# A change to a kernel

A Trainium2 kernel in Tile. Each change is traced through the code before it is run; then its result is given, and at the end why.

## The inputs

From the reference program:

~~~python
D_MODEL = 2048
BATCH = 1
SEQ = 256
DEPTH = 2
N_MIXERS = 4
HEAD_DIM = 128
N_SB_HEADS = D_MODEL // HEAD_DIM
N_FOX_HEADS = D_MODEL // HEAD_DIM
SWA_HEAD_DIM = 64
N_SWA_HEADS = D_MODEL // SWA_HEAD_DIM
N_SWA_KV_HEADS = N_SWA_HEADS // 8
WINDOW = 128
MLA_HEADS = D_MODEL // 128
Q_LORA = D_MODEL // 4
KV_LORA = D_MODEL // 8
QK_NOPE = 128
QK_ROPE = 64
V_HEAD = 128
ROPE_THETA = 10000.0
MEM_LEN = 256
MEM_HEADS = 4
MEM_HEAD_DIM = 128
D_FF = ((8 * D_MODEL // 3 + 255) // 256) * 256
CONV_WIDTH = 3
NUM_BUCKETS = 32
MAX_DISTANCE = 128
Q_BLOCK = 128
EPS = 1e-6
SB_W = N_SB_HEADS * HEAD_DIM
FOX_W = N_FOX_HEADS * HEAD_DIM
SWA_W = N_SWA_HEADS * SWA_HEAD_DIM
SWA_KV_W = N_SWA_KV_HEADS * SWA_HEAD_DIM
MLA_W = MLA_HEADS * V_HEAD
MEM_W = MEM_HEADS * MEM_HEAD_DIM
kernel_name = 'hybrid_interleaved_sb_fox_swa_mla'
~~~

The reference program's inputs, by name, type and shape:

~~~text
x: float32 [1, 256, 2048]
mem: float32 [1, 256, 2048]
positions: int32 [1, 256]
rel_bias: float32 [32, 32]
attn_norm: float32 [2, 2048]
mem_norm: float32 [2, 2048]
w_mem_kv: float32 [2, 2048, 1024]
ffn_norm: float32 [2, 2048]
ffn_w_up: float32 [2, 2048, 11264]
ffn_conv_w: float32 [2, 3, 11264]
ffn_conv_b: float32 [2, 11264]
ffn_w_down: float32 [2, 5632, 2048]
final_norm: float32 [2048]
sb_w_in: float32 [1, 2048, 6656]
sb_w_out: float32 [1, 2560, 2048]
fox_w_in: float32 [1, 2048, 6672]
fox_b_f: float32 [1, 16]
fox_w_out: float32 [1, 2560, 2048]
swa_w_in: float32 [0, 2048, 3072]
swa_sinks: float32 [0, 32]
swa_w_out: float32 [0, 2560, 2048]
mla_w_in: float32 [0, 2048, 1344]
mla_q_norm: float32 [0, 512]
mla_w_uq: float32 [0, 512, 3072]
mla_kv_norm: float32 [0, 256]
mla_w_ukv: float32 [0, 256, 4096]
mla_w_out: float32 [0, 2560, 2048]
~~~

## The kernel

This version passes the check below. Parts that the changes do not touch are left out, as marked.

~~~python
from contextlib import ExitStack
import concourse.bass as bass
import concourse.tile as tile
from concourse import mybir
from concourse._compat import with_exitstack
F32 = mybir.dt.float32
F32R = mybir.dt.float32r
BF16 = mybir.dt.bfloat16
AF = mybir.ActivationFunctionType
ALU = mybir.AluOpType
AX = mybir.AxisListType
P = 128
T = 256
HD = 128
MH = 4
EPS = 1e-6
SCALE = HD ** -0.5
NEG = -1e30
CW = 1024
SPARE = 7
AHEAD = 2
SHIFT = 16
RAW = 7
def thirds(nf):
    a = (nf + 2) // 3
    b = (nf - a + 1) // 2
    return [a, b, nf - a - b]
class Nothing:
    def __getattr__(self, name):
        return self
    def __call__(self, *args, **kwargs):
        return self
    def __getitem__(self, key):
        return self
class Ordered:
    def __init__(self, tc, engine):
        self.tc, self.engine, self.last = tc, engine, None
    def __getattr__(self, name):
        op = getattr(self.engine, name)
        def issue(*args, **kwargs):
            r = op(*args, **kwargs)
            if self.last is not None:
                self.tc.add_manual_dep(r.ins, self.last,
                                       mybir.DependencyInfo(mybir.DependencyClass.NoSync,
                                                            mybir.DependencyReason.DATA), reason="order")
            self.last = r.ins.name
            return r
        return issue
class Late:
    def __init__(self, trunk, items, lo, hi):
        self.trunk, self.items, self.lo, self.hi = trunk, items, lo, hi
    def __len__(self):
        return self.hi - self.lo
    def __iter__(self):
        for i in range(self.lo, self.hi):
            self.trunk.need(self.items, i + 1)
            yield self.items[i]
class Trunk:
    def __init__(self, ctx, tc, a, out, chunks):
        self.a, self.out = a, out
        self.KT = a["xT"].shape[1]
        self.NH = a["wq0"].shape[0]
        self.NF = a["wg0"].shape[0]
        self.chunks, self.moving, self.dry = (*chunks, False) if chunks is not None else ([], set(), True)
        if self.dry:
            no = Nothing()
            self.sp = self.act = self.dve = self.pool = self.pe = no
            self.cp = self.rawp = self.wp = self.padp = self.bigp = self.slots = no
            self.pairp = self.vp = self.sm = self.rp = self.acc = self.zp = self.misc = no
        else:
            nc = tc.nc
            self.sp, self.act, self.dve, self.pool, self.pe = (
                Ordered(tc, e) for e in (nc.sync, nc.scalar, nc.vector, nc.gpsimd, nc.tensor))
            pool = lambda n, b, **k: ctx.enter_context(tc.tile_pool(name=n, bufs=b, **k))
            psum = dict(space=bass.MemoryType.PSUM)
            self.padp = pool("pad", 1)
            self.bigp = pool("big", 1)
            self.wp = pool("w", 1)
            self.slots = pool("slots", MH + max(self.NH, self.KT) + SPARE)
            self.vp = pool("v", 1)
            self.pairp = pool("pair", 3)
            self.rawp = pool("raw", RAW)
            self.cp = pool("const", 1)
            self.sm = pool("small", 2)
            self.rp = pool("rp", 2)
            self.acc = pool("acc", 4, **psum)
# ... lines 87 to 90 left out
        self.chunk = self.loaded = self.copied = 0
        self.raws, self.ws, self.subs = {}, {}, []
    def nm(self, s):
        self.n += 1
        return f"{s}_{self.n}"
    def slot(self, dt=F32R, n=2 * T):
        return self.slots.tile([P, 2 * T], dt, tag="slot", name=self.nm("s"))[:, :n]
    def pair(self, dt=F32):
        return self.pairp.tile([P, 2, 384], dt, tag="pair", name=self.nm("p"))
    def small(self, tag, shape):
        return self.sm.tile(shape, F32, tag=tag, name=self.nm(tag))
    def acc_bank(self):
        return self.acc.tile([P, 2 * T], F32, tag="acc", name=self.nm("acc"))
    def misc_bank(self):
        return self.misc.tile([P, 2 * T], F32, tag="misc", name=self.nm("misc"))
    def pair_bank(self):
        return self.zp.tile([P, 2, 2 * T], F32, tag="zp", name=self.nm("zp"))
    def load(self, name, shape):
        t = self.cp.tile(shape, F32, tag=name, name=name)
        self.act.dma_start(t, self.a[name])
        return t
    def filled(self, name, value, n=P):
        t = self.cp.tile([P, n], F32, tag=name, name=name)
        self.pool.memset(t, value)
        return t
    def triangle(self, name, dt, op, inside, outside, cm, step, blocks=(0,)):
        n = (blocks[-1] + 1) * P
        t = self.slot(F32, n)
        self.pool.memset(t, inside)
        for b in blocks:
            d = t[:, b * P:(b + 1) * P]
            self.pool.affine_select(out=d, in_=d, compare_op=op, fill=outside, base=0, pattern=[[step, P]],
                                    channel_multiplier=cm)
        r = self.cp.tile([P, n], dt, tag=name, name=name)
        self.dve.tensor_copy(r, t)
        return r
    def consts(self):
        self.gains = self.load("gains", [P, 7, self.KT])
        self.mhalf = self.filled("mhalf", -0.5, 2)
        warm = self.small("ms", [P, 2])
        self.act.copy(warm, self.mhalf)
        self.ones = self.filled("ones", 1.0)
        self.ident = self.filled("ident", 0.0)
        self.pool.affine_select(out=self.ident, in_=self.ident, compare_op=ALU.not_equal, fill=1.0, base=0,
                                pattern=[[-1, P]], channel_multiplier=1)
    def late_consts(self):
        cp = self.cp
        self.cw = self.load("convw", [P, 2, 3, 2 * self.NF])
        self.cb = self.load("convb", [P, 2, 2 * self.NF])
        self.bf = self.load("bf", [P, P])
        self.identb = cp.tile([P, P], BF16, tag="identb", name="identb")
        self.dve.tensor_copy(self.identb, self.ident)
        self.negones = cp.tile([P, P], F32R, tag="negones", name="negones")
        self.dve.tensor_scalar(out=self.negones, in0=self.ones, scalar1=-1.0, scalar2=None, op0=ALU.mult)
        yield
        self.negL = self.triangle("negL", F32R, ALU.is_ge, -1.0, 0.0, 1, -1)
        yield
        self.mcausal = self.triangle("mcausal", BF16, ALU.is_ge, 0.0, NEG, 1, -1, (0, 1))
        yield
        self.U = self.triangle("U", F32, ALU.is_ge, 1.0, 0.0, -1, 1)
        self.fsum = cp.tile([P, P], F32, tag="fsum", name="fsum")
        self.pool.memset(self.fsum, 0.0)
        for r in range(0, 6 * self.NH, self.NH):
            for i in range(2):
                d = self.fsum[:, r:r + self.NH]
                self.pool.affine_select(out=d, in_=d, compare_op=ALU.not_equal, fill=1.0, base=-i * self.NH,
                                        pattern=[[-1, self.NH]], channel_multiplier=1)
        yield 3
        heads, self.gate_rows = [], []
        for i, name in enumerate(("queries", "keys")):
            t = cp.tile([P, self.NH], F32, tag=name, name=name)
            self.pool.memset(t, 0.0)
            for b in (0, 32, 64):
                self.pool.affine_select(out=t, in_=t, compare_op=ALU.not_equal, fill=1.0, base=-b - i * self.NH,
                                        pattern=[[-1, self.NH]], channel_multiplier=1)
            heads.append(t)
        yield 2
        for t, name in zip(heads, ("in_queries", "in_keys")):
            r = cp.tile([P, 1], F32, tag=name, name=name)
            self.dve.tensor_reduce(out=r, in_=t, axis=AX.X, op=ALU.add)
            self.gate_rows.append(r)
        self.head_rows = cp.tile([P, self.NH], F32, tag="head_rows", name="head_rows")
        self.dve.tensor_tensor(out=self.head_rows, in0=heads[0], in1=heads[1], op=ALU.add)
    def spawn(self, gen, delay=-1):
        self.bg.append([0, gen])
        if delay < 0:
            self.step(self.bg[-1])
        else:
            self.bg[-1][0] = delay
    def step(self, job):
        try:
            job[0] += next(job[1]) or 0
        except StopIteration:
            self.bg.remove(job)
    def tick(self):
        for job in list(self.bg):
            if job[0] > 0:
                job[0] -= 1
            else:
                self.step(job)
        for sub in self.subs:
            sub()
        self.subs = []
    def need(self, res, n):
        while len(res) < n:
            self.tick()
    def drain(self):
        while self.bg:
            self.tick()
    def load_chunk(self, i, pieces=1):
        src = self.chunks[i]
        n = src.shape[-1]
        raw = self.rawp.tile([P, CW], F32, tag="raw", name=self.nm("raw"))[:, :n]
        for j in range(pieces):
            s = slice(j * n // pieces, (j + 1) * n // pieces)
            self.sp.dma_start(raw[:, s], src[:, s])
        self.raws[i] = raw
    def weight(self, name, i):
        return self.wp.tile([P, CW + (SHIFT if name == "wl" else 0)], F32R, tag=f"{name}{i % (AHEAD + 1)}",
                            name=self.nm(name))
    def shift(self, i):
        return 0 if i in self.moving else SHIFT
    def split_pieces(self, i, pieces):
        raw = self.raws.pop(i)
        n = raw.shape[-1]
        wh, wl = self.weight("wh", i)[:, :n], self.weight("wl", i)[:, self.shift(i):self.shift(i) + n]
        self.ws[i] = (wh, wl)
        for j in range(pieces):
            s = slice(j * n // pieces, (j + 1) * n // pieces)
            self.act.copy(wh[:, s], raw[:, s])
            yield lambda s=s: self.dve.tensor_tensor(out=wl[:, s], in0=raw[:, s], in1=wh[:, s].bitcast(F32),
                                                     op=ALU.subtract)
    def split_chunk(self, i):
        self.subs.extend(self.split_pieces(i, 1))
    def stream(self, src, moving=False):
        if self.dry:
            if moving:
                self.moving.add(len(self.chunks))
            self.chunks.append(src)
            return Nothing(), Nothing()
        i = self.chunk
        self.chunk += 1
        last = len(self.chunks)
        last_load = min(i + AHEAD + RAW, self.loaded + 2, last)
        while self.loaded < last_load:
            self.load_chunk(self.loaded)
            self.loaded += 1
        while self.copied < min(i + AHEAD + 1, last):
            self.split_chunk(self.copied)
            self.copied += 1
        return self.ws.pop(i)
    def mm(self, out, l, r, start=False, stop=False):
        self.pe.matmul(out, l, r, start=start, stop=stop, skip_group_check=True)
    def mm3(self, out, lh, ll, rh, rl, start, stop):
        self.mm(out, lh, rh, start, False)
        self.mm(out, lh, rl, False, False)
        self.mm(out, ll, rh, False, stop)
    def colmm(self, ps, w, c0, acts, start, stop):
        wh, wl = w
        for i, x in enumerate(acts):
            s = slice((c0 + i) * P, (c0 + i + 1) * P)
            last = stop and i == len(acts) - 1
            self.mm(ps, wh[:, s], x, start and i == 0, last)
            self.mm(ps[:, :T], wl[:, s], x[:, :T], False, last)
            if i % 4 == 3 or i == len(acts) - 1:
                self.tick()
    def col_job(self, src, acts):
        per = CW // P
        for c in range(0, len(acts), per):
            part = acts[c:c + per]
            w = self.stream(src[:, c * P:(c + len(part)) * P])
            if c == 0:
                ps = self.acc_bank()
            self.colmm(ps, w, 0, part, c == 0, c + per >= len(acts))
        return ps
    def row_job(self, src, acts, before=None):
        nch = src.shape[0]
        for c in range(nch):
            wh, wl = self.stream(src[c], True)
            if before:
                before(c + 2)
            if c == 0:
                pss = [self.acc_bank() for _ in range(2)]
            for i in range(2):
                x = acts[2 * c + i]
                s = slice(i * 512, (i + 1) * 512)
                first, last = c == i == 0, c == nch - 1 and i == 1
                if before:
                    for j, (at, w) in enumerate(((0, wh), (T, wh), (0, wl))):
                        for b in range(2):
                            self.mm(pss[b], x[:, at + b * P:at + (b + 1) * P], w[:, s], first and j == 0,
                                    last and j == 2)
                else:
                    for b in range(2):
                        self.mm3(pss[b], x[:, b * P:(b + 1) * P], x[:, T + b * P:T + (b + 1) * P],
                                 wh[:, s], wl[:, s], first, last)
                self.tick()
        return pss
    def high(self, dst, src):
        self.act.copy(dst, src)
    def low(self, dst, src, high):
        self.dve.tensor_tensor(out=dst, in0=src, in1=high.bitcast(F32), op=ALU.subtract)
    def gain_high(self, dst, x, g):
        self.act.activation(dst[:, :T], x, AF.Copy, scale=g)
    def gain_low(self, dst, x, g):
        self.dve.scalar_tensor_tensor(out=dst[:, T:], in0=x, scalar=g, in1=dst[:, :T].bitcast(F32),
                                      op0=ALU.mult, op1=ALU.subtract)
    def new_ssq(self):
        return [self.rp.tile([P, T], F32, tag="ssq", name=self.nm("ssq"), bufs=1)]
    def square(self, ssq, x, k):
        sq = ssq[0] if k == 0 else self.slot(F32, T)
        self.act.activation(sq, x, AF.Square)
        return sq
    def add_square(self, ssq, sq, k):
        if k > 0:
            self.pool.tensor_tensor(out=ssq[0], in0=ssq[0], in1=sq, op=ALU.add)
        if k == self.KT - 1:
            ssq.append(None)
    def row_squares(self, name, ssq, lead):
        n = self.KT * P // 512
        part = self.small("part", [P, 2, n])
        pieces = [(b, q) for b in range(2) for q in range(n)]
        raws = []
        for j in range(len(pieces) + lead):
            if j < len(pieces):
                b, q = pieces[j]
                raws.append(self.slot(F32))
                self.sp.dma_start(raws[-1], self.a[name][b][:, q * 512:(q + 1) * 512])
            if j >= lead:
                b, q = pieces[j - lead]
                raw = raws[j - lead]
                self.act.activation(raw, raw, AF.Square, accum_out=part[:, b, q:q + 1])
            if j < len(pieces) + lead - 1:
                yield
        total = self.small("total", [P, 2])
        self.dve.tensor_reduce(out=total, in_=part, axis=AX.X, op=ALU.add)
        ssq.append(total)
    def rnorm(self, ssq, res, scaled=False, rows=False):
        while len(ssq) < (1 if rows else 2):
            yield
        if rows:
            sums = ssq[0]
        else:
            if ssq[1] is None:
                yield 1
            ps = self.misc_bank()
            parts = [sq for sq in ssq if sq is not None]
            for i, sq in enumerate(parts):
                for b in range(2):
                    self.mm(ps[:, b:b + 1], sq[:, b * P:(b + 1) * P], self.ones[:, 0:1], i == b == 0,
                            i == len(parts) - 1)
            yield
            sums = ps[:, 0:2]
        ms = self.small("ms", [P, 2])
        self.dve.tensor_scalar(out=ms, in0=sums, scalar1=1.0 / (self.KT * P), scalar2=EPS,
                               op0=ALU.mult, op1=ALU.add)
        rcol = self.small("rcol", [P, 2])
        self.pool.tensor_tensor(out=rcol, in0=ms, in1=self.mhalf, op=ALU.pow)
        yield
        if res is not None:
            res.append(rcol)
            yield
        self.rB_ps = ps = self.misc_bank()
        for b in range(2):
            self.mm(ps[:, b * P:(b + 1) * P], rcol[:, b:b + 1].to_broadcast([P, P]), self.ident, b == 0, True)
        yield
        rB = self.rp.tile([P, T], F32, tag="rB", name=self.nm("rB"))
        self.act.copy(rB, ps[:, :T])
        got = [rB]
        if scaled:
            rBs = self.rp.tile([P, T], F32, tag="rBs", name=self.nm("rBs"), bufs=1)
            self.dve.tensor_scalar(out=rBs, in0=rB, scalar1=SCALE, scalar2=None, op0=ALU.mult)
            got.append(rBs)
        res.extend(got)
    def halves(self, ps, rB):
        t = self.slot(F32, T)
        self.act.copy(t, ps[:, T:])
        self.dve.tensor_tensor(out=t, in0=ps[:, :T], in1=t, op=ALU.add)
        self.dve.tensor_tensor(out=t, in0=t, in1=rB, op=ALU.mult)
        return t
    def scaled_split(self, dst, ps, res, i):
        while len(res) <= i:
            yield
        t = self.halves(ps, res[i])
        yield
        self.high(dst[:, :T], t)
        yield
        self.low(dst[:, T:], t, dst[:, :T])
    def row_split(self, dst, pss, res):
        while not res:
            yield
        rcol = res[0]
        for b in range(2):
            s = rcol[:, b:b + 1]
            self.act.activation(dst[:, b, 0], pss[b], AF.Copy, scale=s)
            yield
            self.dve.scalar_tensor_tensor(out=dst[:, b, 1], in0=pss[b], scalar=s, in1=dst[:, b, 0].bitcast(F32),
                                          op0=ALU.mult, op1=ALU.subtract)
    def tri_values(self, v, hs, a_h, a_l, os_):
        ps = self.misc_bank()
        for i in range(2):
            q = ps[:, i * T:(i + 1) * T]
            h, l = a_h[:, i], a_l[:, i]
            self.mm3(q, v[:, 0, 0, hs[i]], v[:, 0, 1, hs[i]], h[:, :T], l[:, :T], i == 0, True)
            self.mm3(q[:, P:], v[:, 1, 0, hs[i]], v[:, 1, 1, hs[i]], h[:, T:], l[:, T:], False, True)
        yield from self.outputs(ps, os_)
    def outputs(self, ps, os_):
        yield
        for i, o in enumerate(os_):
            self.high(o[:, :T], ps[:, i * T:(i + 1) * T])
        yield
        for i, o in enumerate(os_):
            self.low(o[:, T:], ps[:, i * T:(i + 1) * T], o[:, :T])
    def strict(self, t):
        for b in (0, 2):
            d = t[:, :, b * P:(b + 1) * P]
            self.pool.affine_select(out=d, in_=d, compare_op=ALU.is_gt, fill=0.0, base=0,
                                    pattern=[[0, 2], [1, P]], channel_multiplier=-1)
    def sb_pair(self, qs, ks, v, hs, os_):
        z = self.pair_bank()
        for i in range(2):
            q, k = qs[i], ks[i]
            self.mm3(z[:, i, :T], k[:, :P], k[:, T:T + P], q[:, :T], q[:, T:], True, True)
            self.mm3(z[:, i, T:384], k[:, P:T], k[:, T + P:], q[:, P:T], q[:, T + P:], False, True)
        zz = z[:, :, :384]
        yield
        sp = self.pair()
        self.act.activation(sp, zz, AF.Abs)
        yield
        self.act.activation(sp, sp, AF.Exp, scale=-1.0)
        yield
        self.act.activation(sp, sp, AF.Ln, bias=1.0)
        yield
        self.dve.scalar_tensor_tensor(out=sp, in0=zz, scalar=0.0, in1=sp, op0=ALU.max, op1=ALU.add)
        yield
        self.strict(sp)
        yield
        sh, sl = self.pair(F32R), self.pair(F32R)
        self.high(sh, sp)
        yield
        self.low(sl, sp, sh)
        yield 1
        for i in range(2):
            for s in (sh[:, i], sl[:, i]):
                self.mm(z[:, i, :384], self.negL, s, stop=True)
                self.mm(z[:, i, P:T], self.negones, s[:, T:], stop=True)
        yield
        w = self.pair()
        self.act.activation(w, zz, AF.Exp)
        yield
        self.strict(w)
# ... lines 442 to 446 left out
        yield
        yield from self.tri_values(v, hs, ah, al, os_)
    def softmax(self, s, w, parts):
        n = len(parts)
        nmx, den, rec = (self.small(t, [P, 4]) for t in ("nmx", "den", "rec"))
        for i, (h, c) in enumerate(parts):
            self.dve.tensor_reduce(out=nmx[:, i:i + 1], in_=s[:, h, c], axis=AX.X, op=ALU.max, negate=True)
        yield
        for i, (h, c) in enumerate(parts):
            self.act.activation(w[h][:, c], s[:, h, c], AF.Exp, bias=nmx[:, i:i + 1], accum_out=den[:, i:i + 1])
        yield
        self.dve.reciprocal(rec[:, :n], den[:, :n])
        for i, (h, c) in enumerate(parts):
            self.dve.tensor_scalar(out=w[h][:, c], in0=w[h][:, c], scalar1=rec[:, i:i + 1], scalar2=None,
                                   op0=ALU.mult)
        yield 1
    def fox_gates(self, xg, res):
        KT, NH = self.KT, self.NH
        n = KT * NH
        raw = self.slot(F32, n).rearrange("p (k h) -> p k h", h=NH)
        self.sp.dma_start(raw, self.a["wf"])
        while len(res) < 3:
            yield
        rcol = res[0]
        W = 2 * NH
        wfs = []
        for k in range(0, KT, 4):
            wf = self.slot()
            parts = wf.rearrange("p (k r a h) -> p k r a h", k=4, a=2, h=NH)
            src = raw[:, k:k + 4].unsqueeze(2).to_broadcast([P, 4, P // W, NH])
# ... lines 477 to 481 left out
        ps = self.misc_bank()
# ... lines 483 to 489 left out
        ps = self.misc_bank()
# ... lines 491 to 508 left out
        ps = self.misc_bank()
# ... lines 510 to 513 left out
        c, rest = self.slot(F32, T), self.slot(F32, T)
        self.act.copy(c, ps[:, :T])
        yield
        hi, mid = self.slot(BF16, T), self.slot(BF16, T)
        c3 = self.slot(BF16, T)
        self.dve.tensor_copy(hi, c)
        self.dve.tensor_tensor(out=rest, in0=c, in1=hi, op=ALU.subtract)
# ... lines 521 to 526 left out
        queries, keys = self.gate_rows
        neg = self.small("neg", [P, 1])
        self.dve.tensor_scalar(out=neg, in0=queries, scalar1=-1.0, scalar2=None, op0=ALU.mult)
        ck, cq = (self.cp.tile([P, T], BF16, tag=n, name=n) for n in ("ck", "cq"))
        self.dve.tensor_scalar(out=ck, in0=c3, scalar1=keys[:, 0:1], scalar2=queries[:, 0:1],
                               op0=ALU.mult, op1=ALU.add)
        self.dve.tensor_scalar(out=cq, in0=c3, scalar1=neg[:, 0:1], scalar2=keys[:, 0:1],
                               op0=ALU.mult, op1=ALU.add)
        self.gates = [ck, cq]
    def fox_pair(self, qs, ks, v, hs, os_, h0):
        while not self.gates:
            yield
        ck, cq = self.gates
        ch = self.slot(BF16).rearrange("p (i q) -> p i q", i=2)
        for i in range(2):
            self.dve.tensor_scalar(out=ch[:, i], in0=cq, scalar1=self.head_rows[:, h0 + i:h0 + i + 1], scalar2=None,
                                   op0=ALU.mult)
        yield
        s = self.pair_bank()
        q0, q1, d = slice(0, P), slice(P, T), slice(T, 384)
        for i in range(2):
            q, k, z = qs[i], ks[i], s[:, i]
            self.mm3(z[:, :T], q[:, q1], q[:, T + P:], k[:, :T], k[:, T:], True, True)
            self.mm3(z[:, d], q[:, q0], q[:, T:T + P], k[:, q0], k[:, T:T + P], False, True)
            self.mm(z[:, :T], ch[:, i, q1], ck, stop=True)
            self.mm(z[:, d], ch[:, i, q0], ck[:, q0], stop=True)
            self.mm(z[:, P:384], self.identb, self.mcausal, stop=True)
        yield
        w = self.pair()
        yield from self.softmax(s, [w[:, i] for i in range(2)],
                                [(i, c) for i in range(2) for c in (slice(0, T), d)])
        pt = self.pair_bank()
# ... lines 559 to 566 left out
        yield
        yield from self.tri_values(v, hs, ph, pl, os_)
    def mem_pair(self, qs, h0, os_):
        s = self.pair_bank()
        for i in range(2):
            q, k = qs[i], self.memk[h0 + i]
            for b in range(2):
                self.mm3(s[:, i, b * T:(b + 1) * T], q[:, b * P:(b + 1) * P], q[:, T + b * P:T + (b + 1) * P],
                         k[:, :T], k[:, T:], b == 0, True)
        yield
        w = [self.slot(F32) for _ in range(2)]
        yield from self.softmax(s, w, [(i, slice(b * T, (b + 1) * T)) for i in range(2) for b in range(2)])
        pt = self.pair_bank()
        for i in range(2):
# ... lines 581 to 584 left out
        yield
        ph, pl = [self.slot() for _ in range(2)], [self.slot() for _ in range(2)]
        for i in range(2):
            self.high(ph[i], pt[:, i])
# ... lines 589 to 591 left out
        yield
        ps = self.misc_bank()
        for i in range(2):
            hs = slice((h0 + i) * HD, (h0 + i + 1) * HD)
            for m in range(2):
                mt = slice(m * T, (m + 1) * T)
                self.mm3(ps[:, i * T:(i + 1) * T], self.memv[:, m, 0, hs], self.memv[:, m, 1, hs],
                         ph[i][:, mt], pl[i][:, mt], i == m == 0, m == 1)
        yield from self.outputs(ps, os_)
    def then(self, gen, done, items):
        yield from gen
        done.extend(items)
    def mem_load(self, l, xm):
        KT = self.KT
        raws = {}
        for k in range(0, KT + 4, 2):
            if k < KT:
                raws[k] = self.slot(F32)
                self.sp.dma_start(raws[k], self.a["memT"][:, k:k + 2, :].rearrange("p a t -> p (a t)"))
            if k < 4:
                yield 3
                continue
            for j in range(2):
                m = k - 4 + j
                src = raws[k - 4][:, j * T:(j + 1) * T]
                g = self.gains[:, 2 + l, m:m + 1]
                t = self.slot()
                self.gain_high(t, src, g)
                yield
                self.gain_low(t, src, g)
                xm.append(t)
            if l == 0:
                yield
    def mem_norm(self, ssq):
        res = []
        yield from self.rnorm(ssq, res, rows=True)
        self.mrcol = self.cp.tile([P, 2], F32, tag="mrcol", name="mrcol")
        self.mrB = self.cp.tile([P, T], F32, tag="mrB", name="mrB")
        yield
        self.dve.tensor_copy(self.mrcol, res[0])
        self.dve.tensor_copy(self.mrB, res[1])
        self.mres.extend([self.mrcol, self.mrB])
    def mem_kv(self, l, xm):
        a = self.a
        self.need(xm, self.KT)
        self.memk = []
        for h in range(MH):
            ps = self.col_job(a[f"wmk{l}"][h], xm)
            t = self.bigp.tile([P, 2 * T], F32R, tag=f"memk{h}", name=self.nm("memk"))
            self.spawn(self.scaled_split(t, ps, self.mres, 1))
            self.memk.append(t)
        pss = self.row_job(a[f"wmv{l}"], xm)
        self.memv = self.bigp.tile([P, 2, 2, 512], F32R, tag="memv", name=self.nm("memv"))
        self.spawn(self.row_split(self.memv, pss, self.mres))
    def mixer(self, l, ssq, before=None):
        a, xg = self.a, self.xg
        os_, om, xm, res = [], [], [], []
        self.spawn(self.rnorm(ssq, res, True, rows=bool(before)), 15 if before else 2)
        if before:
            self.spawn(self.row_squares("xR", ssq, 6), 1)
            mssq = []
            self.spawn(self.row_squares("memR", mssq, 6), 10)
            self.spawn(self.mem_norm(mssq), 26)
        self.spawn(self.mem_load(l, xm), 12 if before else 3)
        if l == 1:
            self.spawn(self.fox_gates(xg, res), 0)
        for g in range(self.NH // 4):
            pss = self.row_job(a[f"wv{l}"][g], xg, before if g == 0 else None)
            if before and g == 0:
                self.spawn(self.late_consts())
            v = self.vp.tile([P, 2, 2, 512], F32R, tag="v", name=self.nm("v"))
            self.spawn(self.row_split(v, pss, res))
            for p in range(2):
                qs, ks, hs, oo = [], [], [], []
                for i in range(2):
                    h = 4 * g + 2 * p + i
                    for name, dst, r in (("wq", qs, 2), ("wk", ks, 1)):
                        ps = self.col_job(a[f"{name}{l}"][h], xg)
                        dst.append(self.slot())
                        self.spawn(self.scaled_split(dst[-1], ps, res, r))
                    hs.append(slice((2 * p + i) * HD, (2 * p + i + 1) * HD))
                    oo.append(self.slot())
                os_.extend(oo)
                if l == 0:
                    self.spawn(self.sb_pair(qs, ks, v, hs, oo), 2)
                else:
                    self.spawn(self.fox_pair(qs, ks, v, hs, oo, 4 * g + 2 * p), 1)
            if g == 0:
                self.mem_kv(l, xm)
        for p in range(MH // 2):
            qs, oo = [], []
            for i in range(2):
                ps = self.col_job(a[f"wqm{l}"][2 * p + i], xg)
                qs.append(self.slot())
                self.spawn(self.scaled_split(qs[-1], ps, res, 2))
                oo.append(self.slot())
            self.spawn(self.then(self.mem_pair(qs, 2 * p, oo), om, oo), 4 if p else 5)
        return os_, om
    def project(self, parts, done):
        for n0 in range(0, self.KT, 4):
            pss = []
            for i, (src, per, acts) in enumerate(parts):
                last = i == len(parts) - 1
                for j in range(0, 4, per):
                    w = self.stream(src(n0 + j))
                    for m in range(per):
                        if i == 0:
                            pss.append(self.acc_bank())
                        self.colmm(pss[j + m], w, m * len(acts), acts, i == 0, last)
                        if last:
                            self.spawn(self.add_to_x(n0 + j + m, pss[j + m], done))
    def add_to_x(self, n, ps, done):
        x = self.x[:, n]
        for half in (ps[:, T:], ps[:, :T]):
            self.dve.tensor_tensor(out=x, in0=half, in1=x, op=ALU.add)
        if done:
            yield
            yield from done(n)
    def next_norm(self, g):
        ssq = self.new_ssq()
        def done(n):
            x, gain = self.x[:, n], self.gains[:, g, n:n + 1]
            self.gain_high(self.xg[n], x, gain)
            sq = self.square(ssq, x, n)
            yield
            self.gain_low(self.xg[n], x, gain)
            self.add_square(ssq, sq, n)
        return ssq, done
    def to_rows(self):
        n = self.KT * P // 512
        self.xr = [pool.tile([P, n, 512], F32, tag=tag, name=f"xr{tag}")
                   for pool, tag in ((self.bigp, "memv"), (self.vp, "v"))]
        self.gain_rows = []
        for g in range(n):
            t = self.bigp.tile([P, 512], F32, tag=f"memk{g}", name=f"gr{g}")
            self.sp.dma_start(t, self.a["gainR"][:, g * 512:(g + 1) * 512])
            self.gain_rows.append(t)
        for k in range(0, self.KT, 2):
            ps = self.misc_bank()
            for b in range(2):
                for j in range(2):
# ... lines 733 to 735 left out
            for b in range(2):
                self.act.copy(self.xr[b][:, k // 4, k % 4 * P:(k % 4 + 2) * P], ps[:, b * T:(b + 1) * T])
            yield 1
    def project_rows(self, src, n, hid, lo, last):
# ... lines 740 to 742 left out
        for g in range(ng):
            pss = None
            held = AHEAD + 1 if last and g == ng - 1 else 1
            for c0 in [*range(nch - held), nch - held]:
                ws = []
                for c in range(c0, nch if c0 == nch - held else c0 + 1):
                    w = self.stream(src[g][:, c * CW:min((c + 1) * CW, n * 512)], True)
                    ws.extend((w, c, i) for i in range(min(2, n - 2 * c)))
                if pss is None:
                    pss = [self.acc_bank() for _ in range(2)]
                steps = [((b,), t) for b in range(2) for t in ws] if len(ws) > 2 else [((0, 1), t) for t in ws]
                for bs, ((wh, wl), c, i) in steps:
                    self.need(hid, lo + 2 * c + i + 1)
                    x, s = hid[lo + 2 * c + i], slice(i * 512, (i + 1) * 512)
                    end = 2 * c + i == n - 1
                    for b in bs:
                        self.mm3(pss[b], x[:, b * P:(b + 1) * P], x[:, T + b * P:T + (b + 1) * P],
                                 wh[:, s], wl[:, s], c == i == 0, end)
                    if len(bs) > 1 or i:
                        self.tick()
                    if end:
                        for b in bs:
                            self.spawn(self.add_to_rows(b, g, pss[b], last))
    def add_to_rows(self, b, g, ps, last):
        x = self.xr[b][:, g]
        self.dve.tensor_tensor(out=x, in0=ps, in1=x, op=ALU.add)
        if not last:
            return
        if g < 3:
            yield
        self.act.activation(self.slot(F32), x, AF.Square, accum_out=self.parts[b][:, g:g + 1])
# ... lines 774 to 779 left out
    def final_start(self):
        n = self.KT * P // 512
        self.y = self.x.rearrange("p (b k) t -> p b (k t)", b=2)
        self.parts = [self.small(f"part{b}", [P, n]) for b in range(2)]
    def finish(self, b):
        total, ms, r = (self.small(f"{t}{b}", [P, 1]) for t in ("total", "ms", "r"))
        self.dve.tensor_reduce(out=total, in_=self.parts[b], axis=AX.X, op=ALU.add)
        self.dve.tensor_scalar(out=ms, in0=total, scalar1=1.0 / (self.KT * P), scalar2=EPS, op0=ALU.mult, op1=ALU.add)
        self.pool.tensor_tensor(out=r, in0=ms, in1=self.mhalf[:, 0:1], op=ALU.pow)
        for g, dma in ((2, self.act), (0, self.sp), (1, self.act), (3, self.sp)):
            y = self.y[:, b, g * 512:(g + 1) * 512]
            if g == 2:
                self.act.activation(y, y, AF.Copy, scale=r)
            else:
                self.dve.tensor_scalar(out=y, in0=y, scalar1=r, scalar2=None, op0=ALU.mult)
            dma.dma_start(self.out[b][:, g * 512:(g + 1) * 512], y)
# ... lines 796 to 809 left out
    def gate(self, ps, rn, l, j, out):
        s = yield from self.conv(ps, rn, l, j)
        self.act.activation(s, s, AF.Silu)
        out.append(s)
    def value(self, ps, rn, l, j, gate, hid):
        c = yield from self.conv(ps, rn, l, self.NF + j)
        while not gate:
            yield
        self.dve.tensor_tensor(out=c, in0=c, in1=gate[0], op=ALU.mult)
        yield
        h = self.slot()
        self.high(h[:, :T], c)
        yield
        self.low(h[:, T:], c, h[:, :T])
        hid.append(h)
    def ffn(self, l, ssq):
        a = self.a
        rn, hid = [], []
# ... lines 828 to 850 left out
    def start(self):
        KT = self.KT
        def fetch(p):
            if 2 * p < KT:
                self.sp.dma_start(self.x[:, 2 * p:2 * p + 2], self.a["xT"][:, 2 * p:2 * p + 2])
        def prepare(p, piece=None):
            for k in (2 * p, 2 * p + 1) if 2 * p < KT else ():
                x, g = self.x[:, k], self.gains[:, 0, k:k + 1]
                self.gain_high(self.xg[k], x, g)
                low = next(piece) if piece else None
                self.gain_low(self.xg[k], x, g)
                if piece:
                    low()
# ... lines 864 to 873 left out
    def place(self):
        self.blank(self.padp, "pad", 1920)
        for i in range(AHEAD + 1):
            for name in ("wh", "wl"):
                t = self.weight(name, i)
                if not self.dry:
                    self.pool.memset(t[:, :1].bitcast(F32), 0.0)
            self.blank(self.wp, f"gap{i}", 512 - 4 * SHIFT)
    def blank(self, pool, tag, size):
        if not self.dry:
            t = pool.tile([P, size // 4], F32, tag=tag, name=tag)
            self.pool.memset(t[:, :1], 0.0)
    def run(self):
        KT = self.KT
        self.place()
        xg = self.bigp.tile([P, KT, 2 * T], F32R, tag="xg", name="xg")
        self.x = self.bigp.tile([P, KT, T], F32, tag="x", name="x")
# ... lines 891 to 893 left out
        ssq, before = self.start()
# ... lines 895 to 907 left out
def trunk_kernel(ctx, tc, arrays, out):
    order = Trunk(ctx, tc, arrays, out, None)
    order.run()
    Trunk(ctx, tc, arrays, out, (order.chunks, order.moving)).run()
def pack(i):
    import numpy as np
    f = {k: np.asarray(v) for k, v in i.items()}
    D = f["x"].shape[-1]
    KT = D // P
    NH = D // HD
    FF = f["ffn_w_down"].shape[1]
    NF = FF // P
    MW = MH * HD
    def cols(w):
        K, N = w.shape
        return np.ascontiguousarray(w.reshape(K // P, P, N // P, P).transpose(2, 1, 0, 3)).reshape(N // P, P, K)
    def rows(w):
        K, N = w.shape
        t = w.reshape(K // (2 * P), 2, P, N // 512, 512).transpose(3, 0, 2, 1, 4)
        return np.ascontiguousarray(t).reshape(N // 512, K // (2 * P), P, 1024)
    def act(x):
        return np.ascontiguousarray(x[0].T.reshape(KT, P, T).transpose(1, 0, 2))
    def vec(g):
        return g.reshape(g.shape[:-1] + (-1, P))
# ... lines 932 to 939 left out
    bf = np.zeros((P, P), np.float32)
# ... lines 941 to 967 left out
def kernel(**inputs):
# ... lines 969 to 973 left out
    aps = {k: nc.dram_tensor(f"in_{k}", v.shape, mybir.dt.from_np(v.dtype), kind="ExternalInput").ap()
           for k, v in arrays.items()}
    shape = (2, P, arrays["gainR"].shape[1])
    out = nc.dram_tensor("out_y", shape, F32, kind="ExternalOutput").ap()
# ... lines 978 to 983 left out
~~~

## The check

Each version is built for the chip and then run in the instruction-level simulator with its race detector on. The run must end, and the outputs must be finite and agree with the reference within bounds. A version can fail by a data race, a semaphore race, a deadlock, NaN or inf, wrong values, a read of memory that it has not written, or a refusal by the build. The simulator fills memory that was never written with NaN and refuses most reads of bytes that still belong to an earlier tile. Tile gives a tile its slot at its first write; tiles of one tag take their slots in the order in which the code first writes them, while other ready work may be reordered; a deadlock over slots is found when the kernel is built.

## Change 1, to the kernel above

~~~diff
--- before.py
+++ after.py
@@ -121,9 +121,10 @@
             d = t[:, b * P:(b + 1) * P]
             self.pool.affine_select(out=d, in_=d, compare_op=op, fill=outside, base=0, pattern=[[step, P]],
                                     channel_multiplier=cm)
+        yield 1
         r = self.cp.tile([P, n], dt, tag=name, name=name)
         self.dve.tensor_copy(r, t)
-        return r
+        setattr(self, name, r)
     def consts(self):
         self.gains = self.load("gains", [P, 7, self.KT])
         self.mhalf = self.filled("mhalf", -0.5, 2)
@@ -135,19 +136,17 @@
                                 pattern=[[-1, P]], channel_multiplier=1)
     def late_consts(self):
         cp = self.cp
-        self.cw = self.load("convw", [P, 2, 3, 2 * self.NF])
-        self.cb = self.load("convb", [P, 2, 2 * self.NF])
-        self.bf = self.load("bf", [P, P])
         self.identb = cp.tile([P, P], BF16, tag="identb", name="identb")
         self.dve.tensor_copy(self.identb, self.ident)
         self.negones = cp.tile([P, P], F32R, tag="negones", name="negones")
         self.dve.tensor_scalar(out=self.negones, in0=self.ones, scalar1=-1.0, scalar2=None, op0=ALU.mult)
         yield
-        self.negL = self.triangle("negL", F32R, ALU.is_ge, -1.0, 0.0, 1, -1)
-        yield
-        self.mcausal = self.triangle("mcausal", BF16, ALU.is_ge, 0.0, NEG, 1, -1, (0, 1))
-        yield
-        self.U = self.triangle("U", F32, ALU.is_ge, 1.0, 0.0, -1, 1)
+        yield from self.triangle("negL", F32R, ALU.is_ge, -1.0, 0.0, 1, -1)
+        yield
+        yield from self.triangle("mcausal", BF16, ALU.is_ge, 0.0, NEG, 1, -1, (0, 1))
+        yield
+        yield from self.triangle("U", F32, ALU.is_ge, 1.0, 0.0, -1, 1)
+        yield
         self.fsum = cp.tile([P, P], F32, tag="fsum", name="fsum")
         self.pool.memset(self.fsum, 0.0)
         for r in range(0, 6 * self.NH, self.NH):
@@ -171,6 +170,10 @@
             self.gate_rows.append(r)
         self.head_rows = cp.tile([P, self.NH], F32, tag="head_rows", name="head_rows")
         self.dve.tensor_tensor(out=self.head_rows, in0=heads[0], in1=heads[1], op=ALU.add)
+        yield 20
+        self.bf = self.load("bf", [P, P])
+        self.cw = self.load("convw", [P, 2, 3, 2 * self.NF])
+        self.cb = self.load("convb", [P, 2, 2 * self.NF])
     def spawn(self, gen, delay=-1):
         self.bg.append([0, gen])
         if delay < 0:
@@ -306,62 +309,55 @@
             self.pool.tensor_tensor(out=ssq[0], in0=ssq[0], in1=sq, op=ALU.add)
         if k == self.KT - 1:
             ssq.append(None)
-    def row_squares(self, name, ssq, lead):
+    def row_norm(self, name, out, lead):
         n = self.KT * P // 512
         part = self.small("part", [P, 2, n])
-        pieces = [(b, q) for b in range(2) for q in range(n)]
-        raws = []
-        for j in range(len(pieces) + lead):
-            if j < len(pieces):
-                b, q = pieces[j]
-                raws.append(self.slot(F32))
-                self.sp.dma_start(raws[-1], self.a[name][b][:, q * 512:(q + 1) * 512])
+        raws = [self.bigp.tile([P, n, 512], F32, tag="memv", name=self.nm("row"))[:, q] for q in range(n)]
+        raws += [self.bigp.tile([P, 512], F32, tag=f"memk{q}", name=self.nm("row")) for q in range(n)]
+        for j in range(2 * n + lead):
+            if j < 2 * n:
+                self.sp.dma_start(raws[j], self.a[name][j // n][:, j % n * 512:(j % n + 1) * 512])
             if j >= lead:
-                b, q = pieces[j - lead]
-                raw = raws[j - lead]
-                self.act.activation(raw, raw, AF.Square, accum_out=part[:, b, q:q + 1])
-            if j < len(pieces) + lead - 1:
+                i = j - lead
+                self.act.activation(raws[i], raws[i], AF.Square, accum_out=part[:, i // n, i % n:i % n + 1])
+            yield
+        total, ms, rcol = (self.small(t, [P, 2]) for t in ("total", "ms", "rcol"))
+        self.dve.tensor_reduce(out=total, in_=part, axis=AX.X, op=ALU.add)
+        self.dve.tensor_scalar(out=ms, in0=total, scalar1=1.0 / (self.KT * P), scalar2=EPS, op0=ALU.mult, op1=ALU.add)
+        self.pool.tensor_tensor(out=rcol, in0=ms, in1=self.mhalf, op=ALU.pow)
+        yield 1
+        out.append(rcol)
+    def rnorm(self, ssq, res, scaled=False, rcol=None):
+        if rcol is None:
+            while len(ssq) < 2:
                 yield
-        total = self.small("total", [P, 2])
-        self.dve.tensor_reduce(out=total, in_=part, axis=AX.X, op=ALU.add)
-        ssq.append(total)
-    def rnorm(self, ssq, res, scaled=False, rows=False):
-        while len(ssq) < (1 if rows else 2):
-            yield
-        if rows:
-            sums = ssq[0]
-        else:
-            if ssq[1] is None:
-                yield 1
+            yield 1
             ps = self.misc_bank()
-            parts = [sq for sq in ssq if sq is not None]
-            for i, sq in enumerate(parts):
-                for b in range(2):
-                    self.mm(ps[:, b:b + 1], sq[:, b * P:(b + 1) * P], self.ones[:, 0:1], i == b == 0,
-                            i == len(parts) - 1)
-            yield
-            sums = ps[:, 0:2]
-        ms = self.small("ms", [P, 2])
-        self.dve.tensor_scalar(out=ms, in0=sums, scalar1=1.0 / (self.KT * P), scalar2=EPS,
-                               op0=ALU.mult, op1=ALU.add)
-        rcol = self.small("rcol", [P, 2])
-        self.pool.tensor_tensor(out=rcol, in0=ms, in1=self.mhalf, op=ALU.pow)
-        yield
-        if res is not None:
-            res.append(rcol)
-            yield
-        self.rB_ps = ps = self.misc_bank()
+            for b in range(2):
+                self.mm(ps[:, b:b + 1], ssq[0][:, b * P:(b + 1) * P], self.ones[:, 0:1], b == 0, True)
+            yield
+            ms = self.small("ms", [P, 2])
+            self.dve.tensor_scalar(out=ms, in0=ps[:, 0:2], scalar1=1.0 / (self.KT * P), scalar2=EPS,
+                                   op0=ALU.mult, op1=ALU.add)
+            rcol = [self.small("rcol", [P, 2])]
+            self.pool.tensor_tensor(out=rcol[0], in0=ms, in1=self.mhalf, op=ALU.pow)
+            yield
+        while not rcol:
+            yield
+        rcol = rcol[0]
+        res.append(rcol)
+        yield
+        ps = self.misc_bank()
         for b in range(2):
             self.mm(ps[:, b * P:(b + 1) * P], rcol[:, b:b + 1].to_broadcast([P, P]), self.ident, b == 0, True)
         yield
         rB = self.rp.tile([P, T], F32, tag="rB", name=self.nm("rB"))
         self.act.copy(rB, ps[:, :T])
-        got = [rB]
+        res.append(rB)
         if scaled:
             rBs = self.rp.tile([P, T], F32, tag="rBs", name=self.nm("rBs"), bufs=1)
             self.dve.tensor_scalar(out=rBs, in0=rB, scalar1=SCALE, scalar2=None, op0=ALU.mult)
-            got.append(rBs)
-        res.extend(got)
+            res.append(rBs)
     def halves(self, ps, rB):
         t = self.slot(F32, T)
         self.act.copy(t, ps[:, T:])
@@ -622,9 +618,9 @@
                 xm.append(t)
             if l == 0:
                 yield
-    def mem_norm(self, ssq):
+    def mem_norm(self, rcol):
         res = []
-        yield from self.rnorm(ssq, res, rows=True)
+        yield from self.rnorm(None, res, False, rcol)
         self.mrcol = self.cp.tile([P, 2], F32, tag="mrcol", name="mrcol")
         self.mrB = self.cp.tile([P, T], F32, tag="mrB", name="mrB")
         yield
@@ -646,19 +642,20 @@
     def mixer(self, l, ssq, before=None):
         a, xg = self.a, self.xg
         os_, om, xm, res = [], [], [], []
-        self.spawn(self.rnorm(ssq, res, True, rows=bool(before)), 15 if before else 2)
         if before:
-            self.spawn(self.row_squares("xR", ssq, 6), 1)
-            mssq = []
-            self.spawn(self.row_squares("memR", mssq, 6), 10)
-            self.spawn(self.mem_norm(mssq), 26)
+            xcol, mcol = [], []
+            self.spawn(self.rnorm(None, res, True, xcol), 15)
+            self.spawn(self.row_norm("xR", xcol, 8), 0)
+            self.spawn(self.row_norm("memR", mcol, 13), 24)
+            self.spawn(self.mem_norm(mcol), 36)
+            self.spawn(self.late_consts(), 3)
+        else:
+            self.spawn(self.rnorm(ssq, res, True), 2)
         self.spawn(self.mem_load(l, xm), 12 if before else 3)
         if l == 1:
             self.spawn(self.fox_gates(xg, res), 0)
         for g in range(self.NH // 4):
             pss = self.row_job(a[f"wv{l}"][g], xg, before if g == 0 else None)
-            if before and g == 0:
-                self.spawn(self.late_consts())
             v = self.vp.tile([P, 2, 2, 512], F32R, tag="v", name=self.nm("v"))
             self.spawn(self.row_split(v, pss, res))
             for p in range(2):
~~~

### Trace

1. The hunks in order.
 - `triangle` becomes a generator. It yields 1 between the Pool fill of its slot and the VectorE copy, then stores the result with `setattr`.
 - `late_consts` uses `yield from` for negL, mcausal and U. Its loads of bf, convw and convb move behind `yield 20`.
 - `row_squares` becomes `row_norm`: raws come from `bigp` tags memv and memk0..3, not from slots, and it makes total, ms and rcol itself.
 - `rnorm` takes a list `rcol`; `self.rB_ps` and the sum over several parts go.
 - `mem_norm` passes that list on.
 - `mixer` changes the spawns: rnorm 15, xR 0 (lead 8), memR 24 (lead 13), mem_norm 36, late_consts 3.

2. Is `triangle` still called as a function anywhere? The printed callers are the three `yield from` lines. `step` does `job[0] += next(job[1]) or 0`, so the yielded 1 costs one extra tick. With delay 3, the first part runs at tick 4. negL fills at 5 and is stored at 7, mcausal at 8 and 10, U at 11 and 13. fsum comes at 14, heads at 18, the reduces and head_rows at 21, and the loads at 42. The names set equal the old attributes, and dtypes and shapes are unchanged.

3. Do readers find these names in time? `row_job` for g=0 ticks 16 times (8 chunks, 2 each), and each `col_job` ticks 4 times (2 chunks of 8 acts). Pair 0 of g=0 ends at tick 16+16=32. `sb_pair` with delay 2 starts at 35 and runs abs 36, exp 37, ln 38, max-add 39, strict 40, high 41, low 42 with yield 1, so `self.negL` is read at 44. It was stored at 7. bf, cw and cb exist from tick 42, and mixer 0 is far from done then. Their users fox_gates (layer 1) and conv come after it. ones and ident are made in `consts`, which also loads the gains that `prepare` already needs before the mixer; the call itself is in the left-out part of run or start.

4. `row_norm` indices: n = 16*128/512 = 4. `raws` holds 4 slices of the [P,4,512] memv tile and 4 memk tiles, so 8 entries. For xR (lead 8), j runs 0..15. j=0 loads b=0, q=0, j=7 loads b=1, q=3. Squares run at j=8..15 with i=0..7 and `part[:, i // n, i % n]` covers all 8 columns. For memR (lead 13), j runs 0..20, loads 0..7, squares at 13..20. Every part element is written before the reduce. The [P,2,4] reduction over X gives [P,2], which matches total. The new operands are all SBUF, and Pool touches only ms, mhalf and rcol, so no PSUM rule applies to it.

5. Do the bigp tiles with one buffer collide? First writes on memv and memk0..3 in code order: xR at ticks 1..8, memR at 25..32, then memk and memv of `mem_kv`. The xR squares are emitted at ticks 9..16, before memR's first DMA, so memR waits on instructions already in the streams. `mem_kv`'s first write of memk0 sits in `scaled_split` behind `while len(res) <= i`, and memv's sits behind `while not res`. Both need mres, which follows all memR squares (last at 45). Tile orders the reuse by release. The sizes, 8192 and 2048 bytes, equal those that `mem_kv` and `to_rows` already use, so no space grows.

6. Could the accumulator banks deadlock because the norm is later? PE is kept in code order, so the rB matmul must be emitted before any matmul that needs a bank whose reader waits for rB. For xR, the reduce runs at 17 with yield 1, and append is at 19. rnorm precedes it in `bg` and sees it at 20, emits its matmuls at 21 and rB, rBs at 22. Banks used: v takes two (ticks 1..16), wq head 0 the third (17..20), wk head 0 the fourth (21..24). The fifth use starts after tick 24. `row_split` reads the first two banks at 20..22. The fifth and later uses therefore find emitted readers, and the rB matmul stands ahead of them.

7. The same for the memory side. memR starts at 25, its last square is at 45, reduce at 46, append at 48. mem_norm stands after it in `bg` and proceeds at 48, matmul 49, rB copy 50, mres extended at 51. g=0 ends at 16+32 = 48 ticks. Was xm ready? mem_load first runs at 13, again at 17, then at 21, three ticks per k for eight values of k, ending near 44, so `need(xm, 16)` adds no ticks. The memk0 job takes ticks 49..52 and its `scaled_split` is spawned after 52, with mres already there. The mem rB matmul at 49 comes before any bank wait that depends on it. This margin is slim but sufficient.

8. Misc banks and accumulation bits: the rB pair of matmuls starts with `b == 0`. The skill page on PSUM says that such a first matmul clears the bits of the bank over the written quadrants, so the second half at columns 128..255 overwrites. In the sum matmul, column 1 finds its bit clear for the same reason. Nothing else writes that misc tile.

9. Small tiles with two buffers. rcol: xR's is read by `row_split` up to g=3 of mixer 0, memR's is copied to mrcol at 51, and the third is the next norm's, emitted after projection. The last old reader is emitted before that. ms: the warm tile, xR, then memR reusing the warm slot, whose write came in `consts`. part and total: two uses each. rB: two, then the next norm. The count of rcol and rB tiles is as before.

10. Slots: 4+16+7 = 27. The sixteen raw uses by row squares vanish. The triangles take one slot each for two ticks at 5..13, before mem_load's first at 13. Pressure falls, and the q and k splits come at most three ticks later. q0 is complete at 24, and the pair reads at 35. The last k of the pair is split at 32..34, also before 35.

11. `rnorm` without rows: `next_norm` gives `[tile]` and `add_square` appends only None, so `ssq[0]` holds the whole sum and `yield 1` matches the old None branch. res ends as [rcol, rB, rBs] with the same indices. `if res is not None` lost nothing, since the old `res.extend(got)` needed a list. Could some left-out line read `self.rB_ps`, or append a real tile to ssq? ffn, conv, start and run are partly left out; no printed line does either, so no verdict rests on it.

12. Dry pass: `Nothing` accepts tile, slicing and calls, the `rcol` lists are real, and generators tick alike, so chunks come in the same order. `rcol is None` is false for the empty list that the mixer passes, as intended.

13. Weighing: no fault was found. The riskiest new access is memR's DMA into memv and memk with `mem_kv` about to take the same tags. It closes on `while len(res) <= i`, which holds the memk writes until mres is filled. Next riskiest is the emission of the memory rB at 49 against the banks. The forecast is a pass, with some doubt from unseen readers of removed names.

Verdict before the run: it passes the check (chance of passing: 87 in 100).

### Result

The version deadlocked.

~~~text
DeadlockException: Deadlock detected!
Tile row_97_612 (needed by I-633, InstDMACopy from kernel.py::41) is waiting for a slot of tag 'memv' of pool 'big' (bufs=1); all of that tag's slots are held by row_96_611.
If the tiles on a line above must be live at the same time, raise bufs= for their tag or give some of them another tag.
  line 975, in kernel: with tile.TileContext(nc) as tc:
~~~

## Why change 1 failed

Another version passed the same check. Against the failing version:

~~~diff
--- before.py
+++ after.py
@@ -312,8 +312,7 @@
     def row_norm(self, name, out, lead):
         n = self.KT * P // 512
         part = self.small("part", [P, 2, n])
-        raws = [self.bigp.tile([P, n, 512], F32, tag="memv", name=self.nm("row"))[:, q] for q in range(n)]
-        raws += [self.bigp.tile([P, 512], F32, tag=f"memk{q}", name=self.nm("row")) for q in range(n)]
+        raws = [self.slot(F32) for q in range(2 * n)]
         for j in range(2 * n + lead):
             if j < 2 * n:
                 self.sp.dma_start(raws[j], self.a[name][j // n][:, j % n * 512:(j % n + 1) * 512])
@@ -646,8 +645,8 @@
             xcol, mcol = [], []
             self.spawn(self.rnorm(None, res, True, xcol), 15)
             self.spawn(self.row_norm("xR", xcol, 8), 0)
-            self.spawn(self.row_norm("memR", mcol, 13), 24)
-            self.spawn(self.mem_norm(mcol), 36)
+            self.spawn(self.row_norm("memR", mcol, 13), 18)
+            self.spawn(self.mem_norm(mcol), 30)
             self.spawn(self.late_consts(), 3)
         else:
             self.spawn(self.rnorm(ssq, res, True), 2)
~~~

`row_norm` builds its raws with `[self.bigp.tile([P, n, 512], F32, tag="memv", name=self.nm("row"))[:, q] for q in range(n)]`. The call to `tile` is inside the comprehension. With n = 4 it makes four separate tiles of 8192 bytes per partition, each used only in slice q, and not one tile cut in four. `self.bigp = pool("big", 1)` gives the tag one slot.

In each call the load at j = 0 writes the first tile, and the load at j = 1, one tick later, writes the second and needs the slot. The first tile's last use is its Square, issued at j = `lead`: for xR the loads are at ticks 1 and 2 and the Square at 9, for memR they are at 25 and 26 and the Square at 38. The message names two neighbouring `memv` tiles of one call: `row_97_612`, needed by the DMA I-633, waits on `row_96_611`. It does not say which call. The number 96 counts the names that `nm` has handed out; the printed code hands out far fewer by tick 1 and about that many by tick 25, so the pair is likely memR's.

`Ordered` chains each engine's instructions. Likely the cycle closes there: later `sp` loads stand behind I-633, `act` work that needs those loads stands before the Square, and the Square must run before the slot is free. The message prints the wait for the slot, not this ring.

The deciding rule, that tiles of one tag share `bufs` slots, comes from the message and from how Tile allocates.

The repair's `raws = [self.slot(F32) for q in range(2 * n)]` gives eight tiles of a tag with 4 + 16 + 7 = 27 slots, so all eight can be live. This is a cure. The earlier memR and `mem_norm` delays do not touch this wait.

On a chip. The build stops while the instructions are being ordered, so no program exists and nothing reaches a chip.

The trace in hindsight. Step 4 went wrong: "`raws` holds 4 slices of the [P,4,512] memv tile". It read the expression as one allocation and checked only the indices. The printed line has `name=self.nm("row")` inside the `for q in range(n)`, so every trip allocates afresh, and all four tiles ask for the one slot of tag `memv`.

Step 5 then asked whether the `bigp` tiles collide, but only between xR, memR and `mem_kv`. It never asked about tiles within a single `row_norm` call. Its own ticks held the answer: for xR, loads at 1..8 and squares at 9..16, so the second tile's write is emitted seven ticks before the first tile's last read. For memR, with lead 13, it is twelve ticks before.

Step 13 ranked memR against `mem_kv` as the riskiest access and forecast a pass. The four `memk` tiles do have distinct tags, `memk{q}`, so within a call only the `memv` line is at fault. The tick counts in steps 2, 5 and 7 stand on recount.

To carry over. When a change moves buffers into a pool with `bufs=1`, count the `tile()` calls, including those run inside a comprehension before a slice is taken. Compare each tag's number of tiles live at once with its slots, using the emission order of the next tile's first write and the previous tile's last read.
